# A change to a kernel

A Trainium2 kernel in Tile. Each change is traced through the code before it is run; then its result is given, and at the end why.

## The inputs

From the reference program:

~~~python
D_MODEL = 1024
BATCH = 1
SEQ = 512
DEPTH = 1
MEM_LEN = 256
POOL_WINDOWS = (2, 4, 8, 16)
POOL_GROUPS = 4
POOL_GROUP_DIM = D_MODEL // 8
POOL_DIM = POOL_GROUPS * POOL_GROUP_DIM
MLA_HEADS = 8
QK_NOPE_DIM = 128
QK_ROPE_DIM = 64
V_HEAD_DIM = 128
Q_LORA_RANK = 384
KV_LORA_RANK = 256
MLA_V_DIM = MLA_HEADS * V_HEAD_DIM
ROPE_THETA = 10000.0
Q_BLOCK = 128
XATTN_HEADS = 4
XATTN_HEAD_DIM = 128
XATTN_DIM = XATTN_HEADS * XATTN_HEAD_DIM
N_BRANCHES = 3
IN_SPLIT_SIZES = (POOL_DIM, Q_LORA_RANK, KV_LORA_RANK, QK_ROPE_DIM, XATTN_DIM, N_BRANCHES * D_MODEL)
D_IN = sum(IN_SPLIT_SIZES)
N_GROUPS = 4
EXPERTS_PER_GROUP = 8
N_EXPERTS = N_GROUPS * EXPERTS_PER_GROUP
TOP_K = 2
D_EXPERT = D_MODEL // 4
MOE_BLOCK = 128
RMS_EPS = 1e-6
NEG_INF = -1e30
kernel_name = "hybrid_pool_mla_memxattn_hmoe"
~~~

The reference program's inputs, by name, type and shape:

~~~text
x: float32 [1, 512, 1024]
mem: float32 [1, 256, 1024]
positions: int32 [1, 512]
mix_norm_g: float32 [1, 1024]
w_in: float32 [1, 1024, 4800]
gate_b: float32 [1, 3, 1024]
q_norm_g: float32 [1, 384]
w_uq: float32 [1, 384, 1536]
kv_norm_g: float32 [1, 256]
w_uk: float32 [1, 256, 1024]
w_uv: float32 [1, 256, 1024]
pool_w: float32 [1, 4, 128, 128]
pool_scale: float32 [1, 512]
mem_norm_g: float32 [1, 1024]
w_mem_kv: float32 [1, 1024, 1024]
w_br_pool: float32 [1, 512, 1024]
w_br_mla: float32 [1, 1024, 1024]
w_br_mem: float32 [1, 512, 1024]
w_out: float32 [1, 1024, 1024]
ffn_norm_g: float32 [1, 1024]
w_router_group: float32 [1, 1024, 4]
b_router_group: float32 [1, 4]
w_router_expert: float32 [1, 1024, 32]
b_router_expert: float32 [1, 32]
w_gate_e: float32 [1, 32, 1024, 256]
w_up_e: float32 [1, 32, 1024, 256]
w_down_e: float32 [1, 32, 256, 1024]
final_norm_g: float32 [1024]
~~~

## The kernel

This version passes the check below. Parts that the changes do not touch are left out, as marked.

~~~python
from contextlib import ExitStack
import numpy as np
import concourse.bass as bass
import concourse.tile as tile
from concourse import mybir
from concourse._compat import with_exitstack
F32 = mybir.dt.float32
F32R = mybir.dt.float32r
BF16 = mybir.dt.bfloat16
I32 = mybir.dt.int32
AF = mybir.ActivationFunctionType
OP = mybir.AluOpType
AX = mybir.AxisListType.X
PSUM = bass.MemoryType.PSUM
DRAM = bass.MemoryType.DRAM
T = 512
D = 1024
MEM = 256
KD = 8
HEADS = 8
XHEADS = 4
WINDOWS = (2, 4, 8, 16)
NG = 4
EPG = 8
NE = 32
DE = 256
CAP = 64
EPS = 1e-6
NEG = -1e30
C_IDENT, C_ONES, C_IOTA1, C_TOKS, C_IO4, C_IO32 = 0, 128, 256, 320, 448, 452
C_TOKID, C_TILE, C_INVF, C_SGN, C_CNT, C_END = 484, 488, 492, 493, 494, 558
B_IDENT, B_ONES, B_MASK, B_TRI = 0, 128, 256, 384
P_MIX, P_MEM, P_Q, P_KV, P_PS, P_GB, P_FFN, P_END = 0, 8, 16, 19, 21, 25, 49, 57
@with_exitstack
def trunk_and_moe(ctx, tc, a, out):
    nc = tc.nc
    v, s, g, pe = nc.vector, nc.scalar, nc.gpsimd, nc.tensor
    def pool(name, **kw):
        return tc.tile_pool(name=name, bufs=1, reuse_waits="tile", **kw)
    opened = []
    class Scope:
        def __init__(self, name, **kw):
            self.cm = pool(name, **kw)
            self.p = self.cm.__enter__()
            opened.append(self)
        def close(self):
            self.cm.__exit__(None, None, None)
            opened.remove(self)
    cst = Scope("cst").p
# ... lines 50 to 53 left out
    UA = UAs.p
    ACs = Scope("ac")
    AC = ACs.p
    UBs = Scope("ub")
    UB = UBs.p
# ... lines 59 to 62 left out
    PA = PAs.p
    n = [0]
    def nm(b):
        n[0] += 1
        return f"{b}{n[0]}"
    def at(dt=F32, shape=(128, 512)):
        return UA.tile(list(shape), dt, tag="u", name=nm("u"), bufs=8)
    def bt(dt=F32, shape=(128, 512)):
        return UB.tile(list(shape), dt, tag="u", name=nm("u"), bufs=5)
    def wt(tag, dt=F32R):
        return G2.tile([128, 1024], dt, tag=tag, name=nm(tag), bufs=3)
    def box():
        c = [W0.tile([128, 2, T], F32R, tag="e0", name=nm("box"), bufs=6) for _ in range(6)]
        return [x[:, i] for x in c for i in range(2)]
    def act(dt=F32):
        return AC.tile([128, 512], dt, tag="a", name=nm("a"), bufs=8)
    def gt(dt=F32, shape=(128, 512)):
        return G1.tile(list(shape), dt, tag="g", name=nm("g"), bufs=36)
    def mt(dt=F32, shape=(128, 512)):
        return G2.tile(list(shape), dt, tag="m", name=nm("m"), bufs=6)
    def rt(dt=F32, shape=(128, 1024)):
        return UA.tile(list(shape), dt, tag="r", name=nm("r"), bufs=3)
    def bank(p, tag, bufs, shape=(128, 512)):
        return p.tile(list(shape), F32, tag=tag, name=nm(tag), bufs=bufs)
    def mmb():
        return bank(PA, "mm", 4)
    K = cst.tile([128, C_END], F32, name="K")
    PR = cst.tile([128, P_END], F32, name="PR")
    KB = cst.tile([128, 512], BF16, name="KB")
    ident = K[:, C_IDENT:C_IDENT + 128]
    ones = K[:, C_ONES:C_ONES + 128]
    eps = cst.tile([128, 1], F32, name="eps")
    wr = cst.tile([128, KD, 36], F32, name="wr")
    brb = cst.tile([128, 36], F32, name="brb")
    sync = nc.sync
    def sub_lo(lo, x, hi, eng):
        eng.tensor_tensor(lo, x, hi.bitcast(F32), op=OP.subtract)
    def split(hi, lo, x, eng=None, scale=None):
        if scale is None:
            s.copy(hi, x)
            sub_lo(lo, x, hi, eng or v)
        else:
            s.activation(hi, x, AF.Copy, scale=scale)
            v.scalar_tensor_tensor(lo, x, scale, hi.bitcast(F32), op0=OP.mult, op1=OP.subtract)
    def rsqrt(dst, ms, inv):
        s.activation(dst, ms, AF.Sqrt, bias=eps[:, 0:1], scale=inv)
        v.reciprocal(dst, dst)
    GORDER = [(1, d) for d in range(KD)] + [(2, 0)] + [(0, d) for d in range(KD)] + [(2, d) for d in range(1, KD)]
# ... lines 111 to 126 left out
    LD = 3
    class Stream:
        raw, done, at = {}, {}, 0
        nload = nsplit = 0
        def load(self, upto):
            while self.nload < min(upto, len(chunks)):
                name, i, cols = chunks[self.nload]
                r = rt()
                sync.dma_start(r[:, :cols], a[name][i][:, :cols])
                self.raw[self.nload] = r
                self.nload += 1
        def split(self, upto):
            while self.nsplit < min(upto, len(chunks)):
                c = self.nsplit
                self.load(c + 1)
                cols = chunks[c][2]
                r = self.raw.pop(c)
                hi, lo = wt("wh"), wt("wl")
                name = chunks[c][0]
                on_v = name == "w_o" or c < 3
                s.copy(hi[:, :cols], r[:, :cols])
                sub_lo(lo[:, :cols], r[:, :cols], hi[:, :cols], v if on_v else g)
                self.done[c] = (hi, lo)
                self.nsplit += 1
        def use(self, name, i, ahead=2):
            c = self.at
            assert chunks[c][:2] == (name, i), (chunks[c], name, i)
            self.at += 1
            self.split(c + 1 + ahead)
            self.load(self.nsplit + LD)
            return self.done.pop(c)
    WS = Stream()
    def mm3(ps, terms, start=True, stop=True):
        m = len(terms)
        for i, (lh, ll, rh, rl) in enumerate(terms):
            pe.matmul(ps, lhsT=lh, rhs=rh, start=start and i == 0, stop=False)
            pe.matmul(ps, lhsT=lh, rhs=rl, start=False, stop=False)
        for i, (lh, ll, rh, rl) in enumerate(terms):
            pe.matmul(ps, lhsT=ll, rhs=rh, start=False, stop=stop and i == m - 1)
    def kterms(w, rhs, n=KD, base=0):
        return [(w[0][:, (base + k) * 128:(base + k + 1) * 128], w[1][:, (base + k) * 128:(base + k + 1) * 128], rhs[k][0], rhs[k][1])
                for k in range(n)]
    late = []
    def defer(n, f):
        late.append([n, f])
    def tick():
        for e in late:
            e[0] -= 1
        for e in [e for e in late if e[0] <= 0]:
            late.remove(e)
            e[1]()
    order = tc.manual_schedule()
# ... lines 179 to 184 left out
    def warm_up(n):
        for i in range(n):
            pe.matmul(wps, lhsT=wz[:, 0:128], rhs=wz, start=True, stop=True)
# ... lines 188 to 190 left out
    Q = [slice(256 * j, 256 * j + 256) for j in range(4)]
# ... lines 192 to 200 left out
    xs = [(xbox[2 * k], xbox[2 * k + 1]) if k < 6 else (bt(F32R), bt(F32R)) for k in range(KD)]
# ... lines 202 to 223 left out
    def unit(name, i, rhs):
        w = WS.use(name, i)
        ps = mmb()
        mm3(ps, kterms(w, rhs))
        tick()
        return ps
    def inproj(c):
        return unit("w_in", c, xs)
    def scaled(ps, alloc, eng=None):
        z = alloc()
        v.tensor_tensor(z, ps, rx, op=OP.mult)
        return z
    def squared(z):
        q = gt()
        s.activation(q, z, AF.Square)
        return q
    def latent_norm(sq):
        ps = mmb()
        for i, q in enumerate(sq):
            pe.matmul(ps, lhsT=ones, rhs=q, start=i == 0, stop=i == len(sq) - 1)
        r = gt()
        rsqrt(r, ps, 1.0 / (128 * len(sq)))
        return r
    def latent_end(z, r, gcol, res):
        v.scalar_tensor_tensor(z, z, PR[:, gcol:gcol + 1], r, op0=OP.mult, op1=OP.mult)
        h, l = gt(F32R), gt(F32R)
        split(h, l, z, g)
        res.append((h, l))
    ms = []
    macc = [None]
    def mem_prep(k2):
        mr = mrs[k2]
        h, l = at(F32R, (128, 2, MEM)), at(F32R, (128, 2, MEM))
        for j in range(2):
            split(h[:, j], l[:, j], mr[:, j], scale=PR[:, P_MEM + 2 * k2 + j:P_MEM + 2 * k2 + j + 1])
            ms.append((h[:, j], l[:, j]))
        sq = gt()
        s.activation(sq, mr.rearrange("p a b -> p (a b)"), AF.Square)
        if macc[0] is None:
            macc[0] = sq
        else:
            v.tensor_tensor(macc[0], macc[0], sq, op=OP.add)
# ... lines 266 to 283 left out
    ps = mmb()
    pe.matmul(ps, lhsT=ones, rhs=acc, start=True, stop=True)
# ... lines 286 to 318 left out
    rmp = cst.tile([128, 2], F32, name="rmp")
# ... lines 320 to 350 left out
            def mix():
                ps = mmb()
                sl = slice(gi * 128, (gi + 1) * 128)
                mm3(ps, [(pw[0][:, sl], pw[1][:, sl], h, l)])
                yh, yl = gt(F32R), gt(F32R)
                def keep():
                    split(yh, yl, ps, scale=PR[:, P_PS + gi:P_PS + gi + 1])
                    yp[gi] = (yh, yl)
                defer(1, keep)
# ... lines 360 to 364 left out
    def softmax(S, w):
        st4 = cst.tile([128, 4], F32, tag="st4", name=nm("st4"), bufs=6)
        v.reduce_max(st4[:, 0:1], S[:, :w], axis=AX, negate=True)
        P = mt()
        s.activation(P[:, :w], S[:, :w], AF.Exp, bias=st4[:, 0:1], accum_out=st4[:, 1:2])
        def finish():
            v.reciprocal(st4[:, 2:3], st4[:, 1:2])
            v.tensor_scalar(P[:, :w], P[:, :w], st4[:, 2:3], None, op0=OP.mult)
        return P, finish
    def ptile():
        return UB.tile([128, 1664], F32R, tag="pt", name=nm("pt"), bufs=2)
    gates = [[None] * KD for _ in range(3)]
    gext = []
    def gate_alloc(b, d):
        if b == 1:
            return act()
        if b == 0:
            return at()
        if d == 0:
            return bt()
        if d <= 5:
            return gt()
        if not gext:
            gext.append(ptile())
        return gext[0][:, (d - 6) * 512:(d - 5) * 512].bitcast(F32)
# ... lines 390 to 413 left out
    GU = gate_units()
    def fill():
        next(GU, None)
        tick()
# ... lines 418 to 422 left out
        ps = mmb()
# ... lines 424 to 442 left out
        split(h, l, vps[j], scale=rmp[:, j:j + 1])
# ... lines 444 to 449 left out
        split(h, l, z, scale=128.0 ** -0.5)
        xq.append((h, l))
    ym = []
    for h_ in range(XHEADS):
# ... lines 454 to 456 left out
        for i in range(4):
            S = bank(PA, "s", 2)
# ... lines 459 to 475 left out
        ps = mmb()
        hs = slice(h_ * 128, (h_ + 1) * 128)
# ... lines 478 to 483 left out
    TWO_PI = 2.0 * np.pi
# ... lines 485 to 487 left out
    MAGIC = 12582912.0
    PI_LO = 3.1415925
    def table(quarter):
        t, m = gt(), mt()
        v.tensor_scalar(m, ang, 1.0 / TWO_PI, 0.25 * quarter, op0=OP.mult, op1=OP.add)
        v.tensor_scalar(m, m, MAGIC, -MAGIC, op0=OP.add, op1=OP.add)
        v.scalar_tensor_tensor(t, m, -c1, ang, op0=OP.mult, op1=OP.add)
        v.scalar_tensor_tensor(t, m, -c2, t, op0=OP.mult, op1=OP.add)
        v.scalar_tensor_tensor(t, m, -c3, t, op0=OP.mult, op1=OP.add)
        v.tensor_scalar(t, t, float(np.pi / 2) * quarter, PI_LO, op0=OP.add, op1=OP.min)
        v.tensor_scalar(t, t, -PI_LO, None, op0=OP.max)
        return t
    def swap(src):
        b = mt()
        for q in range(4):
            o = (q ^ 1) * 32
            s.copy(b[q * 32:(q + 1) * 32], src[o:o + 32])
        return b
# ... lines 506 to 519 left out
    for _ in GU:
# ... lines 521 to 525 left out
    scale = 192.0 ** -0.5
    Q2, V, QK, PT, yb = {}, {}, {}, {}, [None] * HEADS
    def proj_r(p):
        w = WS.use("w_r_", p)
        ps = mmb()
        mm3(ps, kterms(w, cq, 3))
        x, b = mt(), swap(ps)
        v.tensor_tensor(x, ps, cos, op=OP.mult)
# ... lines 534 to 536 left out
        def rest():
            A, B = Q2[p]
            s.activation(A[0:64], x[0:64], AF.Copy, scale=scale)
            s.activation(B[64:128], x[64:128], AF.Copy, scale=scale)
            v.scalar_tensor_tensor(A[64:128], x[0:64], scale, A[0:64].bitcast(F32), op0=OP.mult, op1=OP.subtract)
            v.scalar_tensor_tensor(B[0:64], x[64:128], scale, B[64:128].bitcast(F32), op0=OP.mult, op1=OP.subtract)
# ... lines 543 to 559 left out
    NP = NE // 2
    W = {e: [None] * 12 for e in range(NE)}
    pieces = []
    for p in range(NP):
        first = [(2 * p + b, c) for c in (0, 2) for b in range(2)]
        before = [(2 * p - 2 + b, c) for c in (8, 10) for b in range(2)] if p else []
        pieces += before + first if p == NP - 1 else first + before
        pieces += [(2 * p + b, c) for c in (4, 6) for b in range(2)]
    pieces += [(NE - 2 + b, c) for c in (8, 10) for b in range(2)]
    RING = 40
    ring = {"loaded": 0, "used": 0}
    def place(i):
        j = i % RING
        if j < 24:
            p, q, b = (W0, "e0", 6) if j < 6 else (W1, "e1", 18)
            t = p.tile([128, 2, T], F32, tag=q, name=nm("e"), bufs=b)
        elif j < 33:
            t = (rt() if j in (24, 27, 28) else wt("wl" if j >= 30 else "wh", F32)).rearrange("p (a b) -> p a b", b=T)
        elif j < 36:
            return [mt(), mt()]
        else:
            if j == 36:
                ring["ac"] = W1.tile([128, 8, T], F32, tag="ac", name=nm("ac"), bufs=1)
            t = ring["ac"][:, 2 * (j - 36):2 * (j - 36) + 2]
        return [t]
    def load_piece(i):
        e, c = pieces[i]
        ts = place(i)
        n_ = 2 // len(ts)
        for t in ts:
            if len(ts) == 2:
                t = t.unsqueeze(1)
            sync.dma_start(t, a["w_e"][e, :, c * T:(c + n_) * T].rearrange("p (k f) -> p k f", f=T))
            W[e][c:c + n_] = [t[:, j] for j in range(n_)]
            c += n_
    def load(upto):
        while ring["loaded"] < min(upto, len(pieces)):
            i = ring["loaded"]
            if i % RING == RING - 4 and upto < min(i + 4, len(pieces)):
                return
            if not RING - 4 <= i < RING:
                load_piece(i)
            ring["loaded"] += 1
    def used(n_):
        ring["used"] += n_
        load(ring["used"] + RING)
    def proj_v(p, half, w):
        if half == 0:
            V[p] = []
        ps = mmb().rearrange("p (a b) -> p a b", a=2)
        for i in range(2):
            ts_ = slice((2 * half + i) * 128, (2 * half + i + 1) * 128)
            mm3(ps[:, i], [(ckv[k][0][:, ts_], ckv[k][1][:, ts_], w[0][:, k * 256:(k + 1) * 256], w[1][:, k * 256:(k + 1) * 256])
                           for k in range(2)])
        if p % 2:
            h, l = bt(F32R), bt(F32R)
        else:
            h, l = hbox[8 + 2 * half], hbox[9 + 2 * half]
        h, l = (e.rearrange("p (a b) -> p a b", a=2) for e in (h, l))
        split(h, l, ps)
        V[p] += [(h[:, 0], l[:, 0]), (h[:, 1], l[:, 1])]
    def proj_q(h_, part):
        if part == 0:
            QK[h_] = [WS.use("w_qk", h_, 1 if h_ % 2 else 2), mmb()]
        w, ps = QK[h_][:2]
        mm3(ps, kterms(w, cq, 3)[part:part + 1], start=part == 0, stop=part == 2)
        if part == 2:
            qh, ql = hbox[4 * (h_ % 2)], hbox[4 * (h_ % 2) + 1]
            split(qh, ql, ps, scale=scale)
            QK[h_] = [qh, ql, w]
    def proj_k(h_):
        w = QK[h_].pop()
        ps = mmb()
        mm3(ps, kterms(w, ckv, 2, 3))
        kh, kl_ = hbox[4 * (h_ % 2) + 2], hbox[4 * (h_ % 2) + 3]
        split(kh, kl_, ps)
        QK[h_] += [kh, kl_]
    def scores(h_, i):
        qh, ql, kh, kl_ = QK[h_]
        A = Q2[h_ // 2][h_ % 2]
        w = (i + 1) * 128
        qs = slice(i * 128, w)
        S = bank(PA, "s", 2)
# ... lines 643 to 646 left out
        P, fin = softmax(S, w)
        PT[h_, i] = P
        defer(1, fin)
    def trans(h_, i):
        P = PT.pop((h_, i))
        if i == 3:
            PT[h_] = (ptile(), ptile())
        ph, pl = PT[h_]
        tp = bank(PA, "tp", 2, (128, 4, 128))
        for j in range(i + 1):
            pe.transpose(tp[:, j], P[:, j * 128:(j + 1) * 128], ident)
        split(score_blocks(ph, i), score_blocks(pl, i), tp[:, :i + 1])
    def mix_v(h_):
        ph, pl = PT.pop(h_)
        vv = V[h_ // 2]
        ps = mmb()
        hs = slice((h_ % 2) * 128, (h_ % 2) * 128 + 128)
        for n_, (vi, p) in enumerate(((0, ph), (1, ph), (0, pl))):
            for j in range(4):
                pe.matmul(ps[:, j * 128:], lhsT=vv[j][vi][:, hs], rhs=p[:, 512 * j:512 * j + T - j * 128],
                          start=n_ == 0 and j == 0, stop=n_ == 2 and j == 3)
        h, l = gt(F32R), gt(F32R)
        split(h, l, ps)
        yb[h_] = (h, l)
# ... lines 671 to 679 left out
    bl = {}
    def lat(d, ks, stop=False):
        if d not in bl:
            bl[d] = (WS.use("w_bl", d, 0 if d < 3 else 2), mmb())
        w, ps = bl[d]
        tm = [(w[0][:, k * 128:(k + 1) * 128], w[1][:, k * 128:(k + 1) * 128], yb[k][0], yb[k][1]) for k in ks]
        mm3(ps, tm, start=ks[0] == 0, stop=stop)
    SEQ = "S3 Q0 Q1 S2 t0 Q2 K S1 T3 PV T2 V S0 T1".split()
# ... lines 688 to 736 left out
    def merge(d):
        ps = bl[d][1]
        t = mt()
        v.tensor_tensor(t, ps, gates[1][d], op=OP.mult)
        v.tensor_tensor(t, t, part[d], op=OP.add)
        gates[1][d] = part[d] = None
        h, l = act(F32R), at(F32R)
        split(h, l, t, v if d == KD - 1 else g)
        merged.append((h, l))
# ... lines 746 to 751 left out
        lat(d, list(range(KD)), stop=True)
        merge(d)
    G1s.close()
    W1 = Scope("w1", side="right").p
    xd = dram.tile([T, D], F32, name="xd")
    xo = dram.tile([T, D], F32, name="xo")
# ... lines 758 to 761 left out
        w, ps = bl[d]
# ... lines 763 to 773 left out
    def logits(d, xr):
        for t in range(4):
            pe.matmul(lgs[:, t, 0:36], lhsT=xr[:, t * 128:(t + 1) * 128], rhs=wr[:, d], start=d == 0, stop=d == KD - 1)
    def warm(n):
        ps = bank(PB, "mm", 2)
        for i in range(n):
            pe.matmul(ps, lhsT=KB[:, 0:128], rhs=KB, start=True, stop=True)
    def row_sums(sq):
        st = bank(PB, "mm", 2, (128, 4))
        for t in range(4):
            pe.matmul(st[:, t:t + 1], lhsT=sq[:, t * 128:(t + 1) * 128], rhs=ones[:, 0:1], start=True, stop=True)
        return st
    def turn_x(d, xr):
        tp = bank(PB, "tr", 2, (128, 4, 128))
        for t in range(4):
            pe.transpose(tp[:, t], xr[:, t * 128:(t + 1) * 128], ident)
        return tp
    def keep_x(d, tp):
        s.copy(ACC[:, :, d], tp)
    def put_x(x, k, eng):
        for t in range(4):
            eng.dma_start(x[t * 128:(t + 1) * 128, k * 128:(k + 4) * 128], ACC[:, t, k:k + 4].rearrange("p a b -> p (a b)"))
    bl.clear()
    def row_major():
        return W1.tile([128, 8, T], F32, tag="ac", name=nm("ACC"), bufs=1).rearrange("p (t a) b -> p t (a b)", t=4).rearrange("p t (a b) -> p t a b", b=128)
    ACC = row_major()
    PAs.close()
    PBs = Scope("pb", space=PSUM)
    PB = PBs.p
# ... lines 803 to 805 left out
    XB = W1.tile([128, 3, T], F32, name="XB")
    def load_x(d):
        if d < KD:
            xrs.append(XB[:, d % 3])
            sync.dma_start(xrs[d], a["xT"][:, d])
    load_x(0)
    for d in range(KD):
# ... lines 813 to 827 left out
        if d == KD - 2:
            msq = cst.tile([128, 4], F32, name="msq")
# ... lines 830 to 850 left out
    r2 = cst.tile([128, 4], F32, name="r2")
# ... lines 852 to 859 left out
    def ct2(dt=F32):
        return C2.tile([128, 1024], dt, tag="y", name=nm("y"), bufs=3)
    XG = [ct2(), XB[:, 0:2].rearrange("p a b -> p (a b)")]
# ... lines 863 to 865 left out
    L = R1[:, :, 0:36]
    v.tensor_tensor(L, lgs[:, :, 0:36], r2.unsqueeze(2).broadcast_to([128, 4, 36]), op=OP.mult)
    v.tensor_tensor(L, L, brb.unsqueeze(1).broadcast_to([128, 4, 36]), op=OP.add)
    sm = sm[:, 0:64].rearrange("p (a b) -> p a b", b=4)
    def bc(x, *shape):
        while len(x.shape) < len(shape):
            x = x.unsqueeze(len(x.shape))
        return x.broadcast_to(list(shape))
    def row(c, w):
        return K[:, c:c + w].unsqueeze(1).broadcast_to([128, 4, w])
    def first_max(dst, x, tmp, mx, ix, c, w, op=OP.is_equal):
        v.tensor_reduce(mx, x, axis=AX, op=OP.max)
        v.tensor_tensor(tmp, x, bc(mx, 128, 4, w), op=OP.is_equal)
        v.scalar_tensor_tensor(tmp, tmp, -100.0, row(c, w), op0=OP.mult, op1=OP.add)
        v.tensor_reduce(ix, tmp, axis=AX, op=OP.min)
        v.tensor_tensor(dst, tmp, bc(ix, 128, 4, w), op=op)
# ... lines 882 to 900 left out
    tokr = cst.tile([128, 4, 2], F32R, name="tokr")
    g.tensor_copy(tokr, bc(K[:, C_TOKID:C_TOKID + 4], 128, 4, 2))
    Ab = cst.tile([128, 4, NE], BF16, name="Ab")
    v.tensor_tensor(Ab, A1, A2, op=OP.add)
    cps = bank(PB, "mm", 2, (128, 4, 32))
    for t in range(4):
        for j in range(t):
            pe.matmul(cps[:, t], lhsT=KB[:, B_ONES:B_ONES + 128], rhs=Ab[:, j], start=j == 0, stop=False)
        pe.matmul(cps[:, t], lhsT=KB[:, B_TRI:B_TRI + 128], rhs=Ab[:, t], start=t == 0, stop=True)
    warm(5)
    code = cst.tile([128, 4, NE], F32, name="code")
    v.scalar_tensor_tensor(code, cps, 1.0, Ab, op0=OP.add, op1=OP.mult)
    PBs.close()
    PC = Scope("pc", space=PSUM).p
    iota = K[:, C_IOTA1:C_IOTA1 + CAP].unsqueeze(1).unsqueeze(1)
    toks = K[:, C_TOKS:C_TOKS + 128].unsqueeze(1).broadcast_to([128, 4, 128])
    HALF = (slice(0, CAP), slice(CAP, 2 * CAP))
    def ut(shape, dt=F32):
        return at(dt, shape)
    class Pair:
        def __init__(self, p, cd, inf, wts=None):
            self.cd, self.inf, self.wts, self.xe = cd, inf, wts, []
            self.XG = XG[p % 2]
        def onehot(self):
            self.P = ut((128, 4, 128), F32R) if self is PP[2] else C2.tile([128, 4, 128], F32R, tag="P", name=nm("P"), bufs=2)
            v.tensor_tensor(self.P.rearrange("p t (a b) -> p t a b", b=CAP), iota.broadcast_to([128, 4, 2, CAP]),
                            self.cd.unsqueeze(3).broadcast_to([128, 4, 2, CAP]), op=OP.is_equal)
        def by_slot(self, x, w):
            ips = bank(PC, "at", 1, (128, w))
            for t in range(4):
                pe.matmul(ips, lhsT=self.P[:, t], rhs=x[:, t], start=t == 0, stop=t == 3)
            return ips
        def place(self, tok):
            self.ix = cst.tile([128, 1], I32, tag="ix", name=nm("ix"), bufs=6)
            v.tensor_scalar(self.ix, tok, float(T), None, op0=OP.add)
            return self.ix
        def fetch(self, tok):
            ix = self.place(tok)
            g.indirect_dma_start(out=self.XG, out_offset=None, in_=xd[:, :], in_offset=bass.IndirectOffsetOnAxis(ap=ix[:, :1], axis=0),
                                 bounds_check=T - 1, oob_is_err=False)
        def pick_x(self, k):
            if k % 4 == 0:
                self.xps = bank(PC, "xe", 2, (128, 4, 128))
                self.xe.append(ut((128, 4, 128)))
            for t in range(4):
                pe.matmul(self.xps[:, k % 4], lhsT=ACC[:, t, k], rhs=self.P[:, t].bitcast(F32), start=t == 0, stop=t == 3)
            s.activation(self.xe[-1][:, k % 4], self.xps[:, k % 4], AF.Copy, scale=PR[:, P_FFN + k:P_FFN + k + 1])
        def turn_x(self, c):
            ps = bank(PC, "xe", 2, (128, 4, 128))
            for j in range(4):
                k = 4 * c + j
                pe.transpose(ps[:, j], self.XG[:, k * 128:(k + 1) * 128], ident)
            x = ut((128, 4, 128))
            for j in range(4):
                k = P_FFN + 4 * c + j
                s.activation(x[:, j], ps[:, j], AF.Copy, scale=PR[:, k:k + 1])
            self.xe.append(x)
        def info(self):
            ips = self.by_slot(self.inf, 8)
            it = cst.tile([128, 10], F32, tag="it", name=nm("it"), bufs=5)
            v.tensor_copy(it[:, 0:8], ips)
            v.tensor_tensor(it[:, 8:9], it[:, 4:5], it[:, 5:6], op=OP.add)
            for b, r in enumerate(HALF):
                v.tensor_tensor(it[r, 9:10], it[r, b:b + 1], it[r, b + 2:b + 3], op=OP.add)
            self.it, self.rs, self.wt = it, it[:, 8:9], it[:, 9:10]
        def up(self, k):
            if k == 0:
                self.gu = bank(PC, "gu", 2)
            gu = self.gu
            for b, r in enumerate(HALF):
                pe.matmul(gu[r], lhsT=self.xe[k // 4][:, k % 4, r], rhs=self.wts[b][k], start=k == 0, stop=k == KD - 1)
            if k == KD - 1:
                self.a = ut((128, 512))
                s.activation(self.a[:, 0:256], gu[:, 0:256], AF.Silu, scale=self.rs)
                v.scalar_tensor_tensor(self.a[:, 0:256], gu[:, 256:512], self.rs, self.a[:, 0:256], op0=OP.mult, op1=OP.mult)
        def turn(self):
            tp = bank(PC, "at", 1, (128, 2, 128))
            for j in range(2):
                pe.transpose(tp[:, j], self.a[:, j * 128:(j + 1) * 128], ident)
            self.aT = self.a[:, 256:512].rearrange("p (a b) -> p a b", a=2)
            s.copy(self.aT, tp)
        def down(self, xs=None):
            y = ct2()
            for hf in range(2):
                hs = slice(hf * 512, (hf + 1) * 512)
                ps = self.down_half(hf)
                if hf:
                    v.tensor_scalar(y[:, hs], ps, self.wt, None, op0=OP.mult)
                else:
                    s.activation(y[:, hs], ps, AF.Copy, scale=self.wt)
                if xs is not None:
                    v.scalar_tensor_tensor(xs[:, hs], ps, self.wt, xs[:, hs], op0=OP.mult, op1=OP.add)
            g.indirect_dma_start(out=xo[:, :], out_offset=bass.IndirectOffsetOnAxis(ap=self.ix[:, :1], axis=0), in_=y, in_offset=None,
                                 bounds_check=T - 1, oob_is_err=False, compute_op=OP.add)
        def down_half(self, hf):
            y = bank(PC, "y", 2)
            for k in range(2):
                for b, r in enumerate(HALF):
                    pe.matmul(y[r], lhsT=self.aT[:, k, r], rhs=self.wts[b][8 + 2 * k + hf], start=k == 0, stop=k == 1)
            return y
    def pairs(x):
        return x.rearrange("p t (b a) -> p t a b", b=2)
    PP = [Pair(p, pairs(code)[:, :, p], None) for p in range(NP)]
    for q in PP[:3]:
        q.onehot()
    v.tensor_reduce(sm[:, 6], t4, axis=AX, op=OP.add)
    v.scalar_tensor_tensor(sm[:, 9], sm[:, 8], 1.0, sm[:, 6], op0=OP.add, op1=OP.mult)
    v.reciprocal(sm[:, 10], sm[:, 9])
    v.tensor_tensor(sm[:, 11], sm[:, 10], sm[:, 8], op=OP.mult)
    Wd = R1[:, :, 96:128]
# ... lines 1011 to 1014 left out
    INF = cst.tile([128, 4, NE // 2, 8], F32R, name="INF")
    v.tensor_copy(INF[:, :, :, 0:2], pairs(Wd))
    v.tensor_tensor(INF[:, :, :, 2:4], pairs(Wd), INF[:, :, :, 0:2].bitcast(F32), op=OP.subtract)
    v.tensor_copy(INF[:, :, :, 4], bc(r2, 128, 4, 16))
    v.tensor_tensor(INF[:, :, :, 5], bc(r2, 128, 4, 16), INF[:, :, :, 4].bitcast(F32), op=OP.subtract)
    v.tensor_copy(INF[:, :, :, 6], bc(tok, 128, 4, 16))
    v.tensor_copy(INF[:, :, :, 7], bc(tok, 128, 4, 16))
    nt = cst.tile([128, NE // 2 + 2], F32, name="nt")
    flag = cst.tile([128, 1], I32, name="flag")
    def tiles():
        mps = bank(PC, "y", 2, (128, 32))
        for t in range(4):
            pe.matmul(mps, lhsT=KB[:, B_ONES:B_ONES + 128], rhs=Ab[:, t], start=t == 0, stop=t == 3)
        v.reduce_max(nt[:, 0:16], mps.rearrange("p (b a) -> p a b", b=2), axis=AX)
        v.reduce_max(nt[:, 16:17], nt[:, 0:16], axis=AX)
        v.tensor_scalar(flag, nt[:, 16:17], float(CAP), None, op0=OP.is_gt)
    for p in range(NP):
        PP[p].inf = INF[:, :, p]
    def overflow():
        cdd = dram.tile([NP, 128, 4, 2], F32, name="cdd")
        ind = dram.tile([NP, 128, 4, 8], F32, name="ind")
        ntd = dram.tile([128, NP], F32, name="ntd")
        cdp = ut((128, 4, NP, 2))
        v.tensor_copy(cdp, pairs(code))
        for t in range(4):
            sync.dma_start(cdd[:, :, t].rearrange("a p b -> p a b"), cdp[:, t])
            sync.dma_start(ind[:, :, t].rearrange("a p b -> p a b"), INF[:, t].bitcast(F32))
        sync.dma_start(ntd, nt[:, 0:16])
        with tc.For_i(0, NP, 1) as p:
            ct = cst.tile([128, 2], F32, name="ct")
            sync.dma_start(ct[:, 0:1], ntd[:, bass.ds(p, 1)])
            more = cst.tile([128, 1], I32, name="more")
            v.tensor_scalar(more, ct[:, 0:1], float(CAP), None, op0=OP.is_gt)
            with tc.If(nc.values_load(more[0:1, 0:1], min_val=0, max_val=1) > 0):
                cd = cst.tile([128, 4, 2], F32, name="cd")
                fr = ut((128, 4, 8))
                inf = cst.tile([128, 4, 8], F32R, name="inf")
                sync.dma_start(cd, cdd[bass.ds(p, 1)].rearrange("a p t b -> p (a t) b"))
                sync.dma_start(fr, ind[bass.ds(p, 1)].rearrange("a p t b -> p (a t) b"))
                v.tensor_copy(inf, fr)
                wts = []
                for b in range(2):
                    src = a["w_e"].rearrange("(q two) p f -> q two p f", two=2)[bass.ds(p, 1), b].rearrange("a p f -> p (a f)")
                    wts.append([])
                    for c in range(0, 12, 2):
                        t = W1.tile([128, 2, T], F32, tag="e1", name=nm("e"), bufs=18)
                        sync.dma_start(t, src[:, c * T:(c + 2) * T].rearrange("p (k f) -> p k f", f=T))
                        wts[b] += [t[:, j] for j in range(2)]
                left = cst.tile([128, 8], F32, name="left")
                v.tensor_scalar(left[:, 0:7], K[:, C_IOTA1:C_IOTA1 + 7], float(CAP), ct[:, 0:1], op0=OP.mult, op1=OP.is_lt)
                v.reduce_sum(left[:, 7:8], left[:, 0:7], axis=AX)
                last = cst.tile([128, 1], I32, name="last")
                v.tensor_scalar(last, left[:, 7:8], 1.0, None, op0=OP.add)
                with tc.For_i(1, nc.values_load(last[0:1, 0:1], min_val=2, max_val=8), 1):
                    v.tensor_scalar(cd, cd, -float(CAP), None, op0=OP.add)
                    q = Pair(1, cd, inf, wts)
                    q.onehot()
                    q.info()
                    q.fetch(q.it[:, 6:7])
                    q.turn_x(0)
                    q.turn_x(1)
                    for k in range(KD):
                        q.up(k)
                    q.turn()
                    q.down()
    SEQ0 = "X0 b1 X1 b2 X2 U0 X3 U1 X4 U2 X5 U3 X6 U4 X7 U5 j0 o U6 j1 x0 U7 L x1 j2 j f".split()
    SEQM = "o U0 U1 j U2 t U3 x0 D U4 n U5 x1 U6 f U7 R".split()
    SEQL = "t D U0 U1 N U2 U3 U4 U5 U6 U7".split()
    def rows_in(dst, ix=None):
        if ix is None:
            for t in range(4):
                g.dma_start(dst[:, t].rearrange("p a b -> p (a b)"), xo[t * 128:(t + 1) * 128])
        else:
            g.indirect_dma_start(out=dst, out_offset=None, in_=xo[:, :], in_offset=bass.IndirectOffsetOnAxis(ap=ix[:, :1], axis=0),
                                 bounds_check=T - 1, oob_is_err=False)
    def rows_out(src, ix):
        g.indirect_dma_start(out=out[0], out_offset=bass.IndirectOffsetOnAxis(ap=ix[:, :1], axis=0), in_=src, in_offset=None,
                             bounds_check=T - 1, oob_is_err=False)
    def norm(x, f):
        s.activation(junk, x, AF.Square, accum_out=f[:, 0:1])
        s.activation(f[:, 1:2], f[:, 0:1], AF.Sqrt, bias=eps[:, 0:1], scale=1.0 / D)
        v.reciprocal(f[:, 2:3], f[:, 1:2])
        v.scalar_tensor_tensor(x, x, f[:, 2:3], gf, op0=OP.mult, op1=OP.mult)
    def all_rows():
        for t in range(4):
            x = ACC[:, t].rearrange("p a b -> p (a b)")
            norm(x, fs[:, t])
            sync.dma_start(out[0, t * 128:(t + 1) * 128], x)
    def wide():
        return W0.tile([128, 2, T], F32, tag="e0", name=nm("e"), bufs=6).rearrange("p a b -> p (a b)")
    fs = cst.tile([128, 6, 4], F32, name="fs")
    for p, q in enumerate(PP):
        q.wts = [W[2 * p], W[2 * p + 1]]
        last = p == NP - 1
        for op in (SEQ0 if p == 0 else SEQL if last else SEQM):
            n_ = int(op[1]) if len(op) > 1 else p + 3
            if op[0] == "U":
                q.up(n_)
                if n_ % 2:
                    used(2)
            elif op[0] == "X":
                q.pick_x(n_)
            elif op[0] == "b":
                PP[n_].fetch(PP[n_].by_slot(tokr, 2)[:, 0:1])
            elif op[0] == "x" and not last:
                PP[p + 1].turn_x(n_)
            elif op == "L":
                PP[0].place(PP[0].it[:, 6:7])
                for i in range(RING - 4, RING):
                    load_piece(i)
            elif op == "n" and p == 1:
                tiles()
            elif op[0] in "ojf" and n_ < NP:
                if op[0] == "o":
                    PP[n_].onehot()
                if op[0] == "j":
                    PP[n_].info()
                if op[0] == "f":
                    PP[n_].fetch(PP[n_].it[:, 6:7])
            elif op == "t":
                PP[p - 1].turn()
            elif op == "D":
                PP[p - 1].down(xa if last else None)
                used(4)
                if last:
                    rows_in(xs, q.ix)
            elif op == "R" and p == NP - 2:
                gf, xa, xs, o, junk = (wide() for _ in range(5))
                g.memset(xa, 0.0)
                g.memset(xs, 0.0)
                g.dma_start(gf, a["final_g"].broadcast_to([128, D]))
                ACC = row_major()
                rows_in(ACC)
                rows_in(xa, q.ix)
            elif op == "N":
                all_rows()
                norm(xa, fs[:, 4])
                rows_out(xa, PP[p - 1].ix)
    q.turn()
    f = fs[:, 5]
    s.activation(f[:, 0:1], eps, AF.Sqrt)
    order.__exit__(None, None, None)
    with tc.If(nc.values_load(flag[0:1, 0:1], min_val=0, max_val=1) > 0):
        overflow()
        rows_in(ACC)
        all_rows()
        rows_in(xs, q.ix)
    order = tc.manual_schedule()
    order.__enter__()
    hs = [slice(hf * 512, hf * 512 + 512) for hf in range(2)]
    for hf in range(2):
        ps = q.down_half(hf)
        v.scalar_tensor_tensor(xs[:, hs[hf]], ps, q.wt, xs[:, hs[hf]], op0=OP.mult, op1=OP.add)
        s.activation(junk[:, hs[hf]], xs[:, hs[hf]], AF.Square, accum_out=f[:, hf:hf + 1])
        if hf == 0:
            v.tensor_scalar(f[:, 2:3], f[:, 0:1], 1.0 / D, EPS, op0=OP.mult, op1=OP.add)
    v.tensor_tensor(o[:, hs[0]], xs[:, hs[0]], gf[:, hs[0]], op=OP.mult)
    s.activation(f[:, 3:4], f[:, 1:2], AF.Sqrt, bias=f[:, 2:3], scale=1.0 / D)
    v.reciprocal(f[:, 3:4], f[:, 3:4])
    s.activation(o[:, hs[0]], o[:, hs[0]], AF.Copy, scale=f[:, 3:4])
    v.scalar_tensor_tensor(o[:, hs[1]], xs[:, hs[1]], f[:, 3:4], gf[:, hs[1]], op0=OP.mult, op1=OP.mult)
    rows_out(o, q.ix)
    order.__exit__(None, None, None)
    while opened:
        opened[-1].close()
def score_blocks(t, i):
    b = t[:, 128 * i:128 * i + 128]
    return bass.AP(tensor=b.tensor, offset=b.offset, ap=[list(b.ap[0]), [384, i + 1], [1, 128]])
def layout(i):
    f = lambda x: np.ascontiguousarray(x)
    c = np.zeros((128, C_END), np.float32)
    ar = np.arange(128)
    c[:, C_IDENT:C_IDENT + 128] = np.eye(128)
    c[:, C_ONES:C_ONES + 128] = 1.0
    b = np.concatenate([np.eye(128), np.ones((128, 128)), np.where(ar[None, :] > ar[:, None], NEG, 0.0),
                        ar[:, None] < ar[None, :]], axis=1).astype(np.float32)
    c[:, C_IOTA1:C_IOTA1 + CAP] = np.arange(1, CAP + 1)
    c[:, C_TOKS:C_TOKS + 128] = np.arange(128)
# ... lines 1193 to 1198 left out
    c[:, C_INVF] = np.tile(invf, 4)
    c[:, C_SGN] = np.tile(np.repeat(np.array([-1.0, 1.0]), 32), 2)
    for gi, w in enumerate(WINDOWS):
        c[:, C_CNT + 16 * gi:C_CNT + 16 * (gi + 1)] = np.float32(w) / np.minimum(np.arange(16) + 1, w).astype(np.float32)
    def cols(x, m):
        return x.reshape(m, 128).T
    p = np.concatenate([cols(i["mix_norm_g"], 8), cols(i["mem_norm_g"], 8), cols(i["q_norm_g"], 3), cols(i["kv_norm_g"], 2),
                        cols(i["pool_scale"], 4), cols(i["gate_b"], 24), cols(i["ffn_norm_g"], 8)], axis=1)
    def ktile(w):
        return w.reshape(-1, 128, w.shape[1]).transpose(1, 0, 2)
    def mtiles(w, m):
        k = w.shape[0] // 128
        return f(w.reshape(k, 128, m, 128).transpose(2, 1, 0, 3).reshape(m, 128, k * 128))
    w = i["w_in"][0]
    rope = w[:, 1152:1216]
    order = np.concatenate([w[:, 896:1152], w[:, 512:896], rope, rope, w[:, 0:512], w[:, 1216:]], axis=1)
# ... lines 1215 to 1219 left out
    gu = np.concatenate([i["w_gate_e"][0].reshape(NE, KD, 128, DE), i["w_up_e"][0].reshape(NE, KD, 128, DE)], axis=3)
    gu = gu.transpose(0, 2, 1, 3).reshape(NE, 128, 4096)
# ... lines 1222 to 1244 left out
def kernel(**inputs):
    import concourse.bacc as bacc
    from concourse.bass_utils import run_bass_kernel_spmd
    arrays = layout({k: np.asarray(x) for k, x in inputs.items()})
    nc = bacc.Bacc("TRN2", target_bir_lowering=False, num_devices=1)
    aps = {k: nc.dram_tensor(f"in_{k}", x.shape, mybir.dt.from_np(x.dtype), kind="ExternalInput").ap() for k, x in arrays.items()}
    out = nc.dram_tensor("out_0_dram", (1, T, D), F32, kind="ExternalOutput").ap()
    with tile.TileContext(nc) as tc:
        trunk_and_moe(tc, aps, out)
    r = run_bass_kernel_spmd(nc, [{f"in_{k}": x for k, x in arrays.items()}], core_ids=[0])
    return r.results[0]["out_0_dram"]
~~~

## The check

Each version is built for the chip and then run in the instruction-level simulator with its race detector on. The run must end, and the outputs must be finite and agree with the reference within bounds. A version can fail by a data race, a semaphore race, a deadlock, NaN or inf, wrong values, a read of memory that it has not written, or a refusal by the build. The simulator fills memory that was never written with NaN and refuses most reads of bytes that still belong to an earlier tile. Tile gives a tile its slot at its first write; tiles of one tag take their slots in the order in which the code first writes them, while other ready work may be reordered; a deadlock over slots is found when the kernel is built.

## Change 1, to the kernel above

~~~diff
--- before.py
+++ after.py
@@ -569,7 +569,7 @@
     RING = 40
     ring = {"loaded": 0, "used": 0}
     def place(i):
-        j = i % RING
+        j = i % RING if i < 2 * RING else (i - 2 * RING) % (RING - 4)
         if j < 24:
             p, q, b = (W0, "e0", 6) if j < 6 else (W1, "e1", 18)
             t = p.tile([128, 2, T], F32, tag=q, name=nm("e"), bufs=b)
@@ -595,14 +595,14 @@
     def load(upto):
         while ring["loaded"] < min(upto, len(pieces)):
             i = ring["loaded"]
-            if i % RING == RING - 4 and upto < min(i + 4, len(pieces)):
+            if i == 2 * RING - 4 and upto < i + 4:
                 return
             if not RING - 4 <= i < RING:
                 load_piece(i)
             ring["loaded"] += 1
     def used(n_):
         ring["used"] += n_
-        load(ring["used"] + RING)
+        load(max(min(ring["used"] + RING, 3 * RING - 4), ring["used"] + RING - 4))
     def proj_v(p, half, w):
         if half == 0:
             V[p] = []
@@ -918,8 +918,8 @@
     def ut(shape, dt=F32):
         return at(dt, shape)
     class Pair:
-        def __init__(self, p, cd, inf, wts=None):
-            self.cd, self.inf, self.wts, self.xe = cd, inf, wts, []
+        def __init__(self, p, cd, inf, wts=None, scattered=False):
+            self.cd, self.inf, self.wts, self.xe, self.scattered = cd, inf, wts, [], scattered
             self.XG = XG[p % 2]
         def onehot(self):
             self.P = ut((128, 4, 128), F32R) if self is PP[2] else C2.tile([128, 4, 128], F32R, tag="P", name=nm("P"), bufs=2)
@@ -963,6 +963,12 @@
             for b, r in enumerate(HALF):
                 v.tensor_tensor(it[r, 9:10], it[r, b:b + 1], it[r, b + 2:b + 3], op=OP.add)
             self.it, self.rs, self.wt = it, it[:, 8:9], it[:, 9:10]
+            self.rw = self.rs
+        def where(self):
+            tk = cst.tile([128, 4], F32, tag="tk", name=nm("tk"), bufs=1)
+            v.tensor_scalar(tk, K[:, C_TILE:C_TILE + 4], self.it[:, 6:7], -1.0, op0=OP.subtract, op1=OP.mult)
+            self.PT = ut((128, 4, 128), F32R)
+            v.tensor_tensor(self.PT, toks, tk.unsqueeze(2).broadcast_to([128, 4, 128]), op=OP.is_equal)
         def up(self, k):
             if k == 0:
                 self.gu = bank(PC, "gu", 2)
@@ -972,35 +978,47 @@
             if k == KD - 1:
                 self.a = ut((128, 512))
                 s.activation(self.a[:, 0:256], gu[:, 0:256], AF.Silu, scale=self.rs)
-                v.scalar_tensor_tensor(self.a[:, 0:256], gu[:, 256:512], self.rs, self.a[:, 0:256], op0=OP.mult, op1=OP.mult)
+                v.scalar_tensor_tensor(self.a[:, 0:256], gu[:, 256:512], self.rw, self.a[:, 0:256], op0=OP.mult, op1=OP.mult)
         def turn(self):
             tp = bank(PC, "at", 1, (128, 2, 128))
             for j in range(2):
                 pe.transpose(tp[:, j], self.a[:, j * 128:(j + 1) * 128], ident)
             self.aT = self.a[:, 256:512].rearrange("p (a b) -> p a b", a=2)
             s.copy(self.aT, tp)
-        def down(self, xs=None):
-            y = ct2()
+        def down(self):
+            y = self.y = [ct2()] if self.scattered else [ct2(F32R), ct2(F32R)]
             for hf in range(2):
                 hs = slice(hf * 512, (hf + 1) * 512)
                 ps = self.down_half(hf)
-                if hf:
-                    v.tensor_scalar(y[:, hs], ps, self.wt, None, op0=OP.mult)
+                if not self.scattered:
+                    s.activation(y[0][:, hs], ps, AF.Copy, scale=self.wt)
+                    v.scalar_tensor_tensor(y[1][:, hs], ps, self.wt, y[0][:, hs].bitcast(F32), op0=OP.mult, op1=OP.subtract)
+                elif hf:
+                    v.tensor_scalar(y[0][:, hs], ps, self.wt, None, op0=OP.mult)
                 else:
-                    s.activation(y[:, hs], ps, AF.Copy, scale=self.wt)
-                if xs is not None:
-                    v.scalar_tensor_tensor(xs[:, hs], ps, self.wt, xs[:, hs], op0=OP.mult, op1=OP.add)
-            g.indirect_dma_start(out=xo[:, :], out_offset=bass.IndirectOffsetOnAxis(ap=self.ix[:, :1], axis=0), in_=y, in_offset=None,
-                                 bounds_check=T - 1, oob_is_err=False, compute_op=OP.add)
-        def down_half(self, hf):
-            y = bank(PC, "y", 2)
+                    s.activation(y[0][:, hs], ps, AF.Copy, scale=self.wt)
+            if self.scattered:
+                g.indirect_dma_start(out=xo[:, :], out_offset=bass.IndirectOffsetOnAxis(ap=self.ix[:, :1], axis=0), in_=y[0], in_offset=None,
+                                     bounds_check=T - 1, oob_is_err=False, compute_op=OP.add)
+        def down_half(self, hf, y=None):
+            more = y is not None
+            if not more:
+                y = bank(PC, "y", 2)
             for k in range(2):
                 for b, r in enumerate(HALF):
-                    pe.matmul(y[r], lhsT=self.aT[:, k, r], rhs=self.wts[b][8 + 2 * k + hf], start=k == 0, stop=k == 1)
+                    pe.matmul(y[r], lhsT=self.aT[:, k, r], rhs=self.wts[b][8 + 2 * k + hf], start=k == 0 and not more, stop=k == 1)
             return y
+    def combine(i, q):
+        t, hs = i // 2, slice((i % 2) * 512, (i % 2) * 512 + 512)
+        cb = bank(PC, "cb", 1) if i % 2 else bank(PC, "xe", 2)
+        for j in range(2):
+            pe.matmul(cb, lhsT=q.PT[:, t], rhs=q.y[j][:, hs], start=j == 0, stop=j == 1)
+        dst = ACC[:, t].rearrange("p a b -> p (a b)")[:, hs]
+        v.tensor_tensor(dst, dst, cb, op=OP.add)
     def pairs(x):
         return x.rearrange("p t (b a) -> p t a b", b=2)
-    PP = [Pair(p, pairs(code)[:, :, p], None) for p in range(NP)]
+    SC = 9
+    PP = [Pair(p, pairs(code)[:, :, p], None, scattered=p < SC) for p in range(NP)]
     for q in PP[:3]:
         q.onehot()
     v.tensor_reduce(sm[:, 6], t4, axis=AX, op=OP.add)
@@ -1071,53 +1089,54 @@
                     q.onehot()
                     q.info()
                     q.fetch(q.it[:, 6:7])
+                    q.where()
                     q.turn_x(0)
                     q.turn_x(1)
                     for k in range(KD):
                         q.up(k)
                     q.turn()
                     q.down()
+                    for i in range(8):
+                        combine(i, q)
     SEQ0 = "X0 b1 X1 b2 X2 U0 X3 U1 X4 U2 X5 U3 X6 U4 X7 U5 j0 o U6 j1 x0 U7 L x1 j2 j f".split()
-    SEQM = "o U0 U1 j U2 t U3 x0 D U4 n U5 x1 U6 f U7 R".split()
-    SEQL = "t D U0 U1 N U2 U3 U4 U5 U6 U7".split()
-    def rows_in(dst, ix=None):
-        if ix is None:
-            for t in range(4):
-                g.dma_start(dst[:, t].rearrange("p a b -> p (a b)"), xo[t * 128:(t + 1) * 128])
-        else:
-            g.indirect_dma_start(out=dst, out_offset=None, in_=xo[:, :], in_offset=bass.IndirectOffsetOnAxis(ap=ix[:, :1], axis=0),
-                                 bounds_check=T - 1, oob_is_err=False)
-    def rows_out(src, ix):
-        g.indirect_dma_start(out=out[0], out_offset=bass.IndirectOffsetOnAxis(ap=ix[:, :1], axis=0), in_=src, in_offset=None,
-                             bounds_check=T - 1, oob_is_err=False)
-    def norm(x, f):
-        s.activation(junk, x, AF.Square, accum_out=f[:, 0:1])
-        s.activation(f[:, 1:2], f[:, 0:1], AF.Sqrt, bias=eps[:, 0:1], scale=1.0 / D)
-        v.reciprocal(f[:, 2:3], f[:, 1:2])
-        v.scalar_tensor_tensor(x, x, f[:, 2:3], gf, op0=OP.mult, op1=OP.mult)
-    def all_rows():
-        for t in range(4):
-            x = ACC[:, t].rearrange("p a b -> p (a b)")
-            norm(x, fs[:, t])
-            sync.dma_start(out[0, t * 128:(t + 1) * 128], x)
+    SEQM = "o U0 c U1 j c U2 c t c U3 x0 D n U4 w c U5 c x1 c U6 f c U7".split()
+    SEQL = "t D U0 U1 U2 U3 U4 U5 U6 U7".split()
+    todo = []
+    fs = cst.tile([128, 5, 4], F32, name="fs")
     def wide():
         return W0.tile([128, 2, T], F32, tag="e0", name=nm("e"), bufs=6).rearrange("p a b -> p (a b)")
-    fs = cst.tile([128, 6, 4], F32, name="fs")
     for p, q in enumerate(PP):
         q.wts = [W[2 * p], W[2 * p + 1]]
         last = p == NP - 1
+        if p == NP - 2:
+            gf = XG[0]
+            g.dma_start(gf, a["final_g"].broadcast_to([128, D]))
+        if last:
+            while todo:
+                todo.pop(0)()
+            order.__exit__(None, None, None)
+            with tc.If(nc.values_load(flag[0:1, 0:1], min_val=0, max_val=1) > 0):
+                overflow()
+            order = tc.manual_schedule()
+            order.__enter__()
+            q.rw = fs[:, 0, 3:4]
+            v.tensor_tensor(q.rw, q.rs, q.wt, op=OP.mult)
         for op in (SEQ0 if p == 0 else SEQL if last else SEQM):
             n_ = int(op[1]) if len(op) > 1 else p + 3
             if op[0] == "U":
                 q.up(n_)
                 if n_ % 2:
                     used(2)
+            elif op == "c" and todo:
+                todo.pop(0)()
             elif op[0] == "X":
                 q.pick_x(n_)
             elif op[0] == "b":
                 PP[n_].fetch(PP[n_].by_slot(tokr, 2)[:, 0:1])
             elif op[0] == "x" and not last:
                 PP[p + 1].turn_x(n_)
+            elif op == "w" and SC <= p < NP - 1:
+                q.where()
             elif op == "L":
                 PP[0].place(PP[0].it[:, 6:7])
                 for i in range(RING - 4, RING):
@@ -1134,46 +1153,48 @@
             elif op == "t":
                 PP[p - 1].turn()
             elif op == "D":
-                PP[p - 1].down(xa if last else None)
+                PP[p - 1].down()
                 used(4)
-                if last:
-                    rows_in(xs, q.ix)
-            elif op == "R" and p == NP - 2:
-                gf, xa, xs, o, junk = (wide() for _ in range(5))
-                g.memset(xa, 0.0)
-                g.memset(xs, 0.0)
-                g.dma_start(gf, a["final_g"].broadcast_to([128, D]))
-                ACC = row_major()
-                rows_in(ACC)
-                rows_in(xa, q.ix)
-            elif op == "N":
-                all_rows()
-                norm(xa, fs[:, 4])
-                rows_out(xa, PP[p - 1].ix)
-    q.turn()
-    f = fs[:, 5]
-    s.activation(f[:, 0:1], eps, AF.Sqrt)
-    order.__exit__(None, None, None)
-    with tc.If(nc.values_load(flag[0:1, 0:1], min_val=0, max_val=1) > 0):
-        overflow()
-        rows_in(ACC)
-        all_rows()
-        rows_in(xs, q.ix)
-    order = tc.manual_schedule()
-    order.__enter__()
+                if p == SC:
+                    ACC = row_major()
+                    for t in range(4):
+                        g.dma_start(ACC[:, t].rearrange("p a b -> p (a b)"), xo[t * 128:(t + 1) * 128])
+                if p > SC:
+                    todo += [lambda i=i, q=PP[p - 1]: combine(i, q) for i in range(8)]
+    junk, o = wide(), wide()
     hs = [slice(hf * 512, hf * 512 + 512) for hf in range(2)]
+    s.activation(fs[:, 4, 0:1], q.a[:, 0:1], AF.Sqrt, scale=0.0)
+    ys = [bank(PC, "y", 2) for hf in range(2)]
+    for t in range(4):
+        x = ACC[:, t].rearrange("p a b -> p (a b)")
+        todo.pop(0)()
+        todo.pop(0)()
+        if t == 1:
+            q.turn()
+        for hf in range(2):
+            pe.matmul(ys[hf], lhsT=q.P[:, t].bitcast(F32), rhs=x[:, hs[hf]], start=t == 0, stop=False)
+        f = fs[:, t]
+        s.activation(junk, x, AF.Square, accum_out=f[:, 0:1])
+        s.activation(f[:, 1:2], f[:, 0:1], AF.Sqrt, bias=eps[:, 0:1], scale=1.0 / D)
     for hf in range(2):
-        ps = q.down_half(hf)
-        v.scalar_tensor_tensor(xs[:, hs[hf]], ps, q.wt, xs[:, hs[hf]], op0=OP.mult, op1=OP.add)
-        s.activation(junk[:, hs[hf]], xs[:, hs[hf]], AF.Square, accum_out=f[:, hf:hf + 1])
+        q.down_half(hf, ys[hf])
+    for t in range(4):
+        x = ACC[:, t].rearrange("p a b -> p (a b)")
+        v.reciprocal(fs[:, t, 2:3], fs[:, t, 1:2])
+        v.scalar_tensor_tensor(x, x, fs[:, t, 2:3], gf, op0=OP.mult, op1=OP.mult)
+        sync.dma_start(out[0, t * 128:(t + 1) * 128], x)
+    f = fs[:, 4]
+    for hf in range(2):
+        s.activation(junk[:, hs[hf]], ys[hf], AF.Square, accum_out=f[:, hf:hf + 1])
+        v.tensor_tensor(o[:, hs[hf]], ys[hf], gf[:, hs[hf]], op=OP.mult)
         if hf == 0:
             v.tensor_scalar(f[:, 2:3], f[:, 0:1], 1.0 / D, EPS, op0=OP.mult, op1=OP.add)
-    v.tensor_tensor(o[:, hs[0]], xs[:, hs[0]], gf[:, hs[0]], op=OP.mult)
     s.activation(f[:, 3:4], f[:, 1:2], AF.Sqrt, bias=f[:, 2:3], scale=1.0 / D)
     v.reciprocal(f[:, 3:4], f[:, 3:4])
     s.activation(o[:, hs[0]], o[:, hs[0]], AF.Copy, scale=f[:, 3:4])
-    v.scalar_tensor_tensor(o[:, hs[1]], xs[:, hs[1]], f[:, 3:4], gf[:, hs[1]], op0=OP.mult, op1=OP.mult)
-    rows_out(o, q.ix)
+    v.tensor_scalar(o[:, hs[1]], o[:, hs[1]], f[:, 3:4], None, op0=OP.mult)
+    g.indirect_dma_start(out=out[0], out_offset=bass.IndirectOffsetOnAxis(ap=q.ix[:, :1], axis=0), in_=o, in_offset=None,
+                         bounds_check=T - 1, oob_is_err=False)
     order.__exit__(None, None, None)
     while opened:
         opened[-1].close()
~~~

### Trace

1. Hunks in order.
- `place`: the slot index `j` runs mod 40 below piece 80, then mod 36, so tag "ac" is no longer used for weights from piece 80.
- `load`/`used`: the guard applies only at `i == 76`; lookahead is 40, capped at 116, then 36.
- `Pair.__init__`: new flag `scattered`.
- `info`: `self.rw = self.rs`. New `where`: `tk` (cst, bufs=1) and `PT` (UA tag "u", bufs=8).
- `up`: uses `self.rw`.
- `down`: non-scattered pairs take two `ct2` tiles (tag "y", bufs=3). `down_half` can continue a given bank. New `combine`: PSUM tags "cb" (1) and "xe" (2), adds into `ACC`. `SC = 9`.
- `overflow`: adds `where` and eight `combine` calls.
- Sequences gain "c" and "w". `gf = XG[0]` at p=14. The `If` moves to the start of p=15. `ACC = row_major()` at p=9.
- Tail: `junk`, `o` from "e0"; `ys` takes two "y" banks; new norm and output code.

2. PSUM space. PC holds "at" 1, "xe" 2, "gu" 2, "y" 2 and now "cb" 1: 8 banks, which fits. `PAs.close()` and `PBs.close()` precede it.

3. Weight ring counts. There are 16×12 = 192 pieces. At each "D" in SEQM, `used` stands at 8 (p=0) plus 4 from U1 and U3, plus 4: after D of p it is 12p+4.
- Pieces 76..79 load when `used+40 >= 80`, into a new "ac" tile. They are consumed by about `used` = 80, in p=6.
- From piece 80, j = (i−80) mod 36, and lookahead is 36 once `used` passes 80. Piece 116 (j=0) loads at `used` = 82 and replaces piece 80, now consumed.
- `ACC = row_major()` at p=9 finds "ac" free since p=6. Consistent.

4. Coverage of the result. Pairs 0..8 scatter-add into `xo`; the last is PP[8].down at D of p=9, and the `g.dma_start(ACC..., xo...)` follows it in code, tracked through the `xo` tile. For p>9, `todo` gets 8 combines for PP[p−1]. SEQM has four "c" before D and four after, so each list empties before the next D. PP[14]'s eight are queued at D of p=15 and popped two per `t` in the tail. `where` runs for p=9..14, matching the combined pairs. Every pair is accounted for.

5. Tag "y" in C2, bufs=3, of which `XG[0] = ct2()` is one and stays live throughout. Two slots remain. Can `[ct2(F32R), ct2(F32R)]` at D of p+1 get both? The previous pair's last combine is the fourth "c" of p+1, before D. Both slots are released in time.

6. Tag "u" in UA, 8 slots, first writes in code order. At p=9: U7 of p=8 gives a8; x0 gives xe10[0], w gives PT9, x1 gives xe10[1], U7 gives a9. PT9 is read until the fourth "c" of p=11. Live just before that point: PT9, PT10, xe11 ×2, a10: five. After x0, w, x1 of p=11: PT10, PT11, xe11[1], xe12 ×2: five, and a11 at U7 makes six while xe11[1] is released. With slots taken from the free pool this fits in 8.

7. `gf = XG[0]` at the start of p=14. PP[14] used `XG[0]`, with `turn_x` at p=13; "f" at p=13 has n_=16 and is skipped. PP[15] uses `XG[1]`, and `overflow` builds `Pair(1, ...)`, also `XG[1]`. No later gather overwrites `gf`.

8. `where`: `tk = -(K[C_TILE] - it[6])`, compared with `toks`. The values of `C_TILE` and `tok` are in left-out lines and are not guessed. `self.it` has bufs=5; it(p) is written at p−3 and read until D of p+1, where "j" of p+1 writes it(p+4): five live. For q=PP[15], `it` survives the `If`, where `overflow` takes one more with only it14 and it15 live.

9. The moved `If`: what is live across it? At the start of p=15, `used` = 12·14+4+4 = 176, so `load(212)` has issued all 192 pieces before the block. Unconsumed are pieces 176..191, with j = (i−80) mod 36 = 24..35 for 176..187 and 0..3 for 188..191. None is an "e1" tile (j=6..23). All "e1" readers precede the `If`, so its 12 tiles fit in 18 slots.

10. Tag "u" at the `If`. Live from outside: PT14 (read in the tail), xe15 ×2 (read by U ops of p=15), a14 (read by "t" and D of p=15): four. Inside: `cdp` (released after its DMAs), `fr` (released after `v.tensor_copy(inf, fr)`), then PT, xe ×2, a: four. Total 8 at most, which fits.

11. Tag "P" in C2, bufs=2, at the `If`. `onehot` for PP[15] runs at "o" of p=12. In the old code its last read was `info` at "j" of p=12. The new tail reads it again: `lhsT=q.P[:, t].bitcast(F32)`. So P15 holds one slot to the end; P14 was last read at p=11. No later `onehot` runs outside the `If`, and the overflow pair takes the other slot. In `overflow`, `self is PP[2]` is false, so it uses C2. This closes.

12. Tags "y", "gu", "xe" inside the `If`. PP[13]'s y tiles are released by `while todo`, and PP[14].down comes after the block, so two C2 slots are free for the overflow `down`. gu14 was read at U7 of p=14. No cycle results.

13. Tail PSUM. `ys` takes both "y" banks after D of p=15 released them. The first matmul on `ys[hf]` has `start=t == 0` over 128 partitions, setting all bits of that bank; `down_half(hf, ys[hf])` runs with `start=False` on halves and accumulates. The Trainium skill, PSUM page, states that a start clears only the bank of the output, and the combines use "cb" and "xe", `turn` uses "at". The first half's `stop` does not affect the bits. ScalarE and VectorE both read `ys[hf]`; Tile serialises two engines on one bank of a tile. Each VectorE op has one PSUM input.

14. Tail values. `q.rw = rs*wt` puts the routing weight into `a`, so `ys` = gathered row + weighted expert output. The gathers read `x` after both combines for that `t` and before the in-place normalisation in the second loop. `fs[:, 0, 3:4]` is untouched by columns 0..2. Empty slots have wt=0, so y rows are zero provided the `XG` rows are finite, which earlier gathers or loads in left-out lines decide; `combine` would spread a NaN row, since 0×NaN reaches every token. `XG[0]` skips out-of-bounds rows, so its initial fill matters, and that line (863–865) is left out.

15. Remaining operands. `Sqrt` with `scale=0.0` of `q.a[:, 0:1]` gives sqrt(0); column 0 is later overwritten by `accum_out`. `junk`, `o` need "e0" slots: pieces 188..191 hold four of six, two are free. A token in both experts of a pair would get two PT rows summed. The final scatter follows the row DMAs on `out`, tracked as a write after write. `combine` reads F32R tiles written as F32R.

16. Weighing. No certain fault was found: banks total 8, "y" and "u" fit exactly, ring indices agree. The riskiest new access is the late read of `q.P`, closed because no `onehot` outside the `If` follows p=12. Residual risks are a slot deadlock from the tight tags and NaN through `combine`. The forecast is a pass.

Verdict before the run: it passes the check (chance of passing: 66 in 100).

### Result

The version deadlocked.

~~~text
DeadlockException: Deadlock detected!
Tile u1341_6429 (needed by I-6425, BassTileConditionalBlock from kernel.py::1118) is waiting for a slot of tag 'u' of pool 'ua' (bufs=8); only 4 of that tag's slots are held (by u1323_6332, u1329_6357, u1333_6374, u1336_6391), but this control-flow block can't start until as many are free as its body uses.
If the tiles on a line above must be live at the same time, raise bufs= for their tag or give some of them another tag.
  line 1273, in kernel: with tile.TileContext(nc) as tc:
~~~

## Trying a fix

The message says the conditional block cannot start because tag 'u' of pool 'ua' holds four of its eight slots. Counting names from `nm` gives u1323 and u1333 as PP[15]'s two `xe` tiles, u1329 as PP[14]'s `PT`, u1336 as its `a`, and u1341 as `cdp`. All four are read after the block. The body writes six 'u' tiles: `cdp`, `fr`, `PT`, two `xe` and `a`. Step 10 let later tiles reuse the slots of `cdp` and `fr`, but the block demands more than the four free. Moving the `If` before p=15 and adding `where` set this off. The body must ask for at most four. `cdp` and `fr` only stage data, and "e1" has 18 slots, of which the body takes 12, so both can go there.

~~~diff
--- before.py
+++ after.py
@@ -1053,5 +1053,5 @@
         ind = dram.tile([NP, 128, 4, 8], F32, name="ind")
         ntd = dram.tile([128, NP], F32, name="ntd")
-        cdp = ut((128, 4, NP, 2))
+        cdp = W1.tile([128, 4, NP, 2], F32, tag="e1", name=nm("e"), bufs=18)
         v.tensor_copy(cdp, pairs(code))
         for t in range(4):
@@ -1066,5 +1066,5 @@
             with tc.If(nc.values_load(more[0:1, 0:1], min_val=0, max_val=1) > 0):
                 cd = cst.tile([128, 4, 2], F32, name="cd")
-                fr = ut((128, 4, 8))
+                fr = W1.tile([128, 4, 8], F32, tag="e1", name=nm("e"), bufs=18)
                 inf = cst.tile([128, 4, 8], F32R, name="inf")
                 sync.dma_start(cd, cdd[bass.ds(p, 1)].rearrange("a p t b -> p (a t) b"))
~~~

The body keeps four 'u' tiles, `PT`, two `xe` and `a`, against four free slots, so it fits even if every tile needs its own. Tag "e1" then serves 14 tiles of 18, and no weight piece unread at the block lies there. Tag "y" fits exactly, with two tiles beside `XG[0]`. The remaining risk is a fault hidden behind the deadlock, such as the tail's numbers or the unprinted `C_TILE` values. A pass is likelier than not. Chance of passing: 77 in 100.

The patched version passed the check.

The pass confirms that the shortage of "u" slots was the only fault the check meets; the patched version was not run on a chip. The patch cures the fault for the check: the body writes four 'u' tiles where four are free. It spends only spare "e1" slots. Neither tile was moved alone, so whether a body with five 'u' tiles could start with four slots free is open. Whether the check's inputs set `flag`, so that the body ran, is not printed.

## Why change 1 failed

The rule comes from the message: a control-flow block cannot start until as many slots of a tag are free as its body uses. Slots whose readers can run only after the block cannot be released before it, so a wait on them never ends. The message gives no count for the body; it shows only that four slots are too few.

In the kernel before the change the block followed the last `q.turn()`, where only `q.a` held a slot: seven free against five tiles.

On a chip. The build stops while the instructions are being ordered, so no program exists and nothing reaches a chip.

The trace in hindsight. Step 10 went wrong. It counted the four outside holders correctly, then wrote: "`cdp` (released after its DMAs), `fr` (released after `v.tensor_copy(inf, fr)`), then PT, xe ×2, a: four. Total 8 at most, which fits." It assumed without checking that the block asks only for that peak of four. The kernel before the change had room for every "u" tile of the body, so its pass gave no support to the assumption for that tag. With zero margin resting on unverified builder behaviour, the step should have stayed open.

Step 16's claim that "u" fits exactly is false for the same reason. The ring numbers of steps 3 and 9 recount correctly. The trace named no second fault; its NaN risk through `combine` rests on lines left out, which the patch does not touch, and the patched run did not meet it.

To carry over. When a control-flow block is moved, gains tiles or has more tiles live across it, take each tag of which a tile stays live across the block. Count the tiles of that tag that the body allocates, and compare with `bufs` minus the live ones. Where only reuse inside the block makes them fit, leave the question open. Allocating more tiles than there are slots is not by itself a fault: in the patched body the one slot of "cb" serves four tiles.
